# A change to a kernel

A Trainium2 kernel in raw Bass. Each change is traced through the code before it is run; then its result is given, and at the end why.

## The inputs

From the reference program:

~~~python
D_MODEL = 1024
BATCH = 1
SEQ = 256
DEPTH = 2
N_MIXERS = 2
HEAD_DIM = 64
N_Q_HEADS = D_MODEL // HEAD_DIM
N_KV_HEADS = N_Q_HEADS // 4
GQA_GROUP = N_Q_HEADS // N_KV_HEADS
WINDOW = 128
BLOCK = 128
ROT_DIM = HEAD_DIM // 4
ROPE_THETA = 500000.0
LRU_WIDTH = D_MODEL
LRU_BLOCKS = 4
LRU_BLOCK_W = LRU_WIDTH // LRU_BLOCKS
CONV_WIDTH = 4
CONV_LEFT = 2
LRU_C = 8.0
N_EXPERTS = 16
EXPERT_FF = D_MODEL
CAPACITY_FACTOR = 2
LN_EPS = 1e-5
ALPHA = (2 * DEPTH) ** 0.25
BETA = (8 * DEPTH) ** -0.25
N_ATTN_LAYERS = (DEPTH + 1) // 2
N_LRU_LAYERS = DEPTH // 2
GRID_W = 64
CTX_LEN = 256
DEEPNORM_ALPHA = (2 * DEPTH) ** 0.25
DEEPNORM_BETA = (8 * DEPTH) ** -0.25
LN_EPS_2 = 1e-6
N_EVEN = (DEPTH + 1) // 2
N_ODD = DEPTH // 2
GLA_HEADS = 4
GLA_DK = 64
GLA_DV = 128
GLA_QK_W = GLA_HEADS * GLA_DK
GLA_V_W = GLA_HEADS * GLA_DV
GLA_GATE_RANK = 16
GLA_TAU = 16.0
GLA_CHUNK = 64
MLA_HEADS = 8
MLA_NOPE = 64
MLA_ROPE = 32
MLA_V = 64
MLA_Q_RANK = 256
MLA_KV_RANK = 128
Q_BLOCK = 128
def setup_inputs(seed=0):
    out = dict(first_inputs(seed))
    for name, value in second_inputs(seed + 1).items():
        if name != "x":
            out[name + "_2"] = value
    return out
def setup_inputs(seed=0):
    import zlib
    import numpy as np
    out = dict(_drawn_inputs(seed))
    spreads = {}
    factors = {'attn_sink': 8.0,
     'lru_b_rgate': 8.0,
     'lru_b_igate': 8.0,
     'ctx_2': 3.227,
     'ada_b_2': 4.372,
     'gla_b_2': 7.516,
     'gla_norm_g_2': 8.0,
     'mla_q_norm_g_2': 8.0,
     'mla_w_uq_2': 3.756,
     'mla_kv_norm_g_2': 8.0,
     'sgu_b_2': 4.807}
    for name, (base, spread) in spreads.items():
        noise = np.random.default_rng([zlib.crc32(name.encode()), seed]).standard_normal(out[name].shape)
        drawn = base * np.exp(spread * noise) if base else spread * noise
        out[name] = __import__('jax').numpy.asarray(drawn.astype(out[name].dtype))
    for name, factor in factors.items():
        out[name] = (out[name] * factor).astype(out[name].dtype)
    return out
~~~

## The kernel

This version passes the check below. Parts that the changes do not touch are left out, as marked.

~~~python
from contextlib import ExitStack
import numpy as np
import concourse.bass as bass
from concourse import mybir
F32 = mybir.dt.float32
U32 = mybir.dt.uint32
F32R = mybir.dt.float32r
ACT = mybir.ActivationFunctionType
ALU = mybir.AluOpType
AX = mybir.AxisListType
P = 128
D = 1024
S = 256
H = S // P
T = D // P
# ... lines 16 to 18 left out
EPS_SECOND = 1e-6
UNIT = 4096
# ... lines 21 to 23 left out
NQ, NKV, HD = 16, 4, 64
GROUP = NQ // NKV
ROT = HD // 4
# ... lines 27 to 31 left out
PACK = P // CAP
# ... lines 33 to 43 left out
QR, KVR = 256, 128
CKR = KVR + MR
# ... lines 46 to 51 left out
C_GQ, C_GK, C_GV, C_LR, C_GG, C_CQ, C_CKV, C_KR, C_MG = 0, 256, 512, 1024, 1056, 1568, 1824, 1952, 1984
# ... lines 53 to 57 left out
STAGES = (("attention", "ln_mix_g", "ln_mix_b", 0), ("moe0", "ln_ffn_g", "ln_ffn_b", 0),
          ("recurrent", "ln_mix_g", "ln_mix_b", 1), ("moe1", "ln_ffn_g", "ln_ffn_b", 1),
          ("even", "post_ln_g_2", "post_ln_b_2", 0), ("odd", "post_ln_g_2", "post_ln_b_2", 1))
BEFORE = dict(zip([s[0] for s in STAGES], ["input"] + [s[0] for s in STAGES]))
EVEN_W = (("narrow", ((C_LR, 32), (C_CQ, QR + CKR))), ("qk", ((C_GQ, 512),)), ("v", ((C_GV, 512),)),
# ... lines 63 to 105 left out
    def tell(self, name, *events, by=1):
        self.count[name] = self.count.get(name, 0) + by
        for event in events:
            self.value[event] = (self.sem(name), self.count[name])
        return self.sem(name), by
    def after(self, *event):
        if self.counting:
            return self.value.get(event, (None, 0))
        return self.value[event]
    def now(self, name):
        return self.sem(name), self.count[name]
class Counted:
    def then_inc(self, sem, by):
        return self
# ... lines 120 to 124 left out
        self.engine, self.counting, self.passed = engine, counting, {}
# ... lines 126 to 129 left out
    def wait_ge(self, sem, value):
        if self.counting or value <= self.passed.get(id(sem), 0):
            return
        self.passed[id(sem)] = value
        self.engine.wait_ge(sem, value)
# ... lines 135 to 144 left out
        self.bn_stats, self.bn_aggr = pick(engine.bn_stats), pick(engine.bn_aggr)
# ... lines 146 to 160 left out
    def take(self, name, *dims, dt=F32):
        v = self.place(name, self.at, dims, dt)
        self.at += -(-int(np.prod(dims)) // 8) * 8
        return v
# ... lines 165 to 169 left out
def units():
    order, occupant, state = [], {}, {"slots": list(range(SLOTS)), "at": 0}
    def put(name, slot=None):
        if slot is None:
            slot = state["slots"][state["at"] % len(state["slots"])]
# ... lines 175 to 196 left out
    for layer in range(DEPTH):
# ... lines 198 to 200 left out
        for slot in turn[0:3]:
# ... lines 202 to 205 left out
        for slot in turn[5:7]:
# ... lines 207 to 217 left out
    for i, (name, _) in enumerate(EVEN_W):
# ... lines 219 to 225 left out
    for slot in range(TAIL_SLOT, SLOTS):
        occupant[slot] = "latents"
    for name, _ in ODD_W:
# ... lines 229 to 233 left out
class Program:
    def __init__(self, nc, sig, buf, dram, out, rows_dram, counting):
        self.nc, self.sig, self.B, self.d, self.out, self.rows_dram = nc, sig, buf, dram, out, rows_dram
        sig.counting, sig.count = counting, {}
# ... lines 238 to 255 left out
    def unit(self, name, c=512, t=T):
        slots, r = self.B.slot, self.B.slot_r
        at = {n: slot for n, slot, _ in self.B.units}
        shape = lambda ap: ap[:, 0:t * c].rearrange("p (t c) -> p t c", t=t)
        return shape(r[at[f"{name}_hi"]]), shape(r[at[name]])
    def plain(self, name):
        return self.B.slot[self.B.place_of[name]]
    def split_weights_scalar(self, name, n=UNIT):
        sig, a = self.sig, self.a
        raw, hi = self.plain(name), self.B.slot_r[self.B.place_of[f"{name}_hi"]]
        before = self.B.before_of[f"{name}_hi"]
        if before is not None:
            a.wait_ge(*sig.after("free", before))
        for i in range(4):
# ... lines 270 to 276 stand in the diff
        if name != "qkv2":
# ... lines 278 to 284 stand in the diff
            v.wait_ge(*sig.after("rounded", name, i))
            v.tensor_tensor(lo[:, c], raw[:, c], hi[:, c], ALU.subtract).then_inc(*sig.tell("weights_split", ("weights", name, i)))
# ... lines 287 to 292 stand in the diff
            pe.wait_ge(*sig.after("x", BEFORE[stage], half))
            for pair in range(T // 2):
                for t in (2 * pair, 2 * pair + 1):
                    o = (t % 2) * S + half * P
                    last = pe.transpose(banks[pair][:, o:o + P], x[:, half, t::T], self.B.ident)
                if half == 1:
                    last.then_inc(*sig.tell("tensor_turned", ("x_turned", stage, pair)))
    def split_x_scalar(self, stage, banks, hi):
        sig, a = self.sig, self.a
        for pair in range(T // 2):
            a.wait_ge(*sig.after("x_turned", stage, pair))
            a.copy(hi[:, 2 * pair:2 * pair + 2, :].rearrange("p a b -> p (a b)"), banks[pair]).then_inc(
                *sig.tell("x_rounded", ("x_rounded", stage, pair)))
    def split_x_vector(self, stage, banks, hi, lo):
        sig, v = self.sig, self.v
        for pair in range(T // 2):
            flat = lambda x: x[:, 2 * pair:2 * pair + 2, :].rearrange("p a b -> p (a b)")
            v.wait_ge(*sig.after("x_turned", stage, pair))
            v.wait_ge(*sig.after("x_rounded", stage, pair))
            v.tensor_tensor(flat(lo), banks[pair], flat(hi), ALU.subtract).then_inc(
                *sig.tell("x_split", ("features", stage, pair)))
    def out_product_tensor(self, stage, banks, y, y_event, names, free):
        sig, pe = self.sig, self.pe
        w = [self.plain(name).rearrange("p (t c) -> p t c", t=T) for name in names]
        for half in range(H):
            rows = slice(half * P, (half + 1) * P)
            for c in range(2):
                if free[2 * half + c] is not None:
                    pe.wait_ge(*sig.after(*free[2 * half + c]))
                pe.wait_ge(*sig.after("arrived", names[c]))
# ... lines 323 to 328 left out
    def norm_rows_scalar(self, stage):
        sig, a, d = self.sig, self.a, self.d
        _, gain, bias, i = next(s for s in STAGES if s[0] == stage)
        a.wait_ge(*sig.after("x", BEFORE[stage], 1))
        a.dma_start(self.B.gain, d[gain][i].partition_broadcast(P)).then_inc(*sig.tell("norm_rows", ("rows", stage), by=16))
        a.dma_start(self.B.bias, d[bias][i].partition_broadcast(P)).then_inc(*sig.tell("norm_rows", ("rows", stage), by=16))
    def stats_vector(self, stage, half, c):
        sig, v, B = self.sig, self.v, self.B
        v.wait_ge(*sig.after("summed", stage, half, c))
        v.bn_stats(B.stats[:, half, 6 * c:6 * c + 6], B.x[:, half, c * 512:(c + 1) * 512]).then_inc(
            *sig.tell("moments", ("moments", stage, half, c)))
    def norm_vector(self, stage, half, eps):
        sig, v, B = self.sig, self.v, self.B
        x = B.x[:, half, :]
        one = slice(half, half + 1)
# ... lines 344 to 353 left out
    def norm_pool(self, stage, half):
        sig, g, B = self.sig, self.g, self.B
        one = slice(half, half + 1)
        g.wait_ge(*sig.after("variance", stage, half))
        g.tensor_tensor(B.rstd[:, one], B.var[:, one], B.minus_half[:, 0:1], ALU.pow).then_inc(
            *sig.tell("deviation", ("deviation", stage, half)))
    def residual_vector(self, stage, banks):
        sig, v, x = self.sig, self.v, self.B.x
        for half in range(H):
# ... lines 363 to 370 left out
        sig, sp, d, B = self.sig, self.sp, self.d, self.B
        sp.dma_start(B.ident, d["k_ident"]).then_inc(*sig.tell("ident_loaded", ("ident",), by=16))
        x_rows = d["x"].rearrange("o (h p) d -> p (o h) d", p=P)
        for half in range(H):
            sp.dma_start(B.x[:, half, :], x_rows[:, half, :]).then_inc(*sig.tell(f"x{half}_loaded", ("x", "input", half), by=16))
        for name, slot, before in B.units:
# ... lines 377 to 391 left out
        for half in range(H):
# ... lines 393 to 396 left out
        sig, sp, d, B = self.sig, self.sp, self.d, self.B
# ... lines 398 to 439 left out
    def feature_pair(self, stage, name, w, cols, h, bank, width=P):
        sig, pe = self.sig, self.pe
# ... lines 442 to 449 left out
        sig, pe = self.sig, self.pe
# ... lines 451 to 463 left out
        sig, pe, B, K = self.sig, self.pe, self.B, self.B.bank
# ... lines 465 to 496 left out
        for half in range(H):
# ... lines 498 to 562 left out
    def rotate_heads_vector(self, part, at, heads):
        sig, v, B = self.sig, self.v, self.B
        view = B.qkv[:, :, at:at + heads * HD].rearrange("p h (n d) -> p h n d", d=HD)
        lo, hi = view[:, :, :, 0:ROT // 2], view[:, :, :, ROT // 2:ROT]
        tmp = [t[:, :, 0:heads, :] for t in B.rope_tmp]
# ... lines 568 to 579 left out
        sig, v, B, K = self.sig, self.v, self.B, self.B.bank
# ... lines 581 to 594 left out
        for c, half in ((2, 0), (2, 1), (0, 0), (0, 1)):
# ... lines 596 to 637 left out
    def attention_scalar(self):
        sig, a, B, K, d = self.sig, self.a, self.B, self.B.bank, self.d
# ... lines 640 to 658 left out
        for n in range(NQ + 3):
            if 1 <= n <= NQ:
# ... lines 661 to 664 left out
                for half in range(H):
                    a.activation(B.sm[i % 3][:, half, :], K[self.SCORE_BANKS[i % 2]][:, half * S:(half + 1) * S], ACT.Exp,
                                 scale=HD ** -0.5, bias=B.neg_max[:, i, half:half + 1],
                                 accum_out=B.total[:, i, half:half + 1]).then_inc(*sig.tell("exponentials"))
# ... lines 669 to 679 left out
    def attention_pool(self):
        sig, g, B, d = self.sig, self.g, self.B, self.d
# ... lines 682 to 687 left out
        for name, key, at in COLUMNS:
            a = d[key]
            names = " ".join(["a", "b", "c"][:len(a.shape) - 1])
            flat = a.rearrange(f"{names} (n k) -> ({names} n) k", k=P)
# ... lines 692 to 694 left out
        for half in range(H):
            self.norm_pool("attention", half)
    def modulation_tensor(self, layer, c):
        sig, pe, B = self.sig, self.pe, self.B
        w = self.plain(f"ada{layer}{c}").rearrange("p (t c) -> p t c", t=T)
        bank = B.bank[6 + c // 4][:, c % 4 * P:c % 4 * P + P]
# ... lines 701 to 707 left out
        sig, v, B = self.sig, self.v, self.B
# ... lines 709 to 716 left out
    def modulation_bias_pool(self, layer):
        sig, g, B = self.sig, self.g, self.B
        bias = self.d["ada_b_2"][layer].rearrange("(c j n) -> j c n", j=PACK, n=P)
# ... lines 720 to 724 left out
        sig, g, B = self.sig, self.g, self.B
# ... lines 726 to 730 left out
        for slot, r in ((0, 0), (1, 1)) if layer == 0 else ((2, 0),):
# ... lines 732 to 735 left out
        sig, v, B = self.sig, self.v, self.B
        v.wait_ge(*sig.after("modulation_loaded", layer))
        for slot in (0, 1) if layer == 0 else (2,):
# ... lines 739 to 748 left out
        sig, pe, B = self.sig, self.pe, self.B
        for _ in range(14):
# ... lines 751 to 778 left out
        for half in range(H):
            tokens(f"v0{half}", "ctx_kv", wk, 256, 256, half)
        yield
        for half in range(H):
# ... lines 783 to 790 left out
        for half in range(H):
# ... lines 792 to 822 left out
        sig, v, B = self.sig, self.v, self.B
        for _ in range(6):
# ... lines 825 to 829 left out
        for _ in range(6):
            yield
        v.wait_ge(*sig.after("ctx_loaded"))
        for half in range(H):
# ... lines 834 to 842 left out
        for half in range(H):
# ... lines 844 to 910 left out
        sig, a, B = self.sig, self.a, self.B
        for _ in range(14 + 4):
# ... lines 913 to 952 left out
        sig, g, B, d = self.sig, self.g, self.B, self.d
        self.modulation_store_pool(0)
        for _ in range(7):
# ... lines 956 to 959 left out
        for _ in range(7):
# ... lines 961 to 963 left out
        for _ in range(4 + 5):
# ... lines 965 to 969 left out
        sig, a = self.sig, self.a
# ... lines 971 to 975 left out
        sig, v = self.sig, self.v
# ... lines 977 to 979 left out
        sig, g = self.sig, self.g
# ... lines 981 to 983 left out
        sig, v = self.sig, self.v
        self.rms_vector(f"{who}_latent", ss, KVR)
        v.wait_ge(*sig.after("root_mean", f"{who}_latent"))
        for half in range(H):
# ... lines 988 to 990 left out
        sig, pe, B = self.sig, self.pe, self.B
        pe.wait_ge(*sig.after("latents_scaled", who))
        for half in range(H):
# ... lines 994 to 1002 left out
        pe, B = self.pe, self.B
# ... lines 1004 to 1013 left out
        sig, a = self.sig, self.a
# ... lines 1015 to 1018 left out
        a.activation(ti, ti, ACT.Exp, scale=-1.0).then_inc(*sig.tell("log_terms"))
        a.wait_ge(*sig.now("log_terms"))
        a.activation(ti, ti, ACT.Ln, bias=1.0).then_inc(*sig.tell("log_terms", ("log_terms", who, i)))
    def log_gates_vector(self, who, i, z, t):
        sig, v = self.sig, self.v
# ... lines 1024 to 1028 left out
        sig, pe, B, K = self.sig, self.pe, self.B, self.B.bank
        stage = f"moe{layer}"
# ... lines 1031 to 1035 left out
        for half in range(H):
            pe.wait_ge(*sig.after("x", BEFORE[stage], half))
        for half in range(H):
# ... lines 1039 to 1045 left out
        for half in range(H):
# ... lines 1047 to 1053 left out
        for half in range(H):
# ... lines 1055 to 1058 left out
        for half in range(H):
# ... lines 1060 to 1075 left out
        for half in range(H):
# ... lines 1077 to 1147 left out
    def experts_vector(self, layer, side):
        sig, v, B, K = self.sig, self.v, self.B, self.B.bank
        stage = f"moe{layer}"
# ... lines 1151 to 1165 left out
        for half in range(H):
# ... lines 1167 to 1173 left out
        for _ in range(CAP // 8):
# ... lines 1175 to 1188 left out
        for half in range(H):
# ... lines 1190 to 1193 left out
        for half in range(H):
# ... lines 1195 to 1203 left out
        for half in range(H):
# ... lines 1205 to 1207 left out
        for e in range(NE):
# ... lines 1209 to 1226 left out
            if r == PACK - 1:
                for half in range(H):
                    for c in range(2):
                        xsum = B.x[:, half, c * 512:(c + 1) * 512]
                        v.wait_ge(*sig.after("add", stage, half, c, grp))
                        if grp:
                            v.wait_ge(*sig.after("summed", stage, half, c, grp - 1))
                        v.tensor_tensor(xsum, xsum, K[(4, 0)[c]], ALU.add).then_inc(
# ... lines 1235 to 1239 left out
    def experts_scalar(self, layer, side):
        sig, a, B, K = self.sig, self.a, self.B, self.B.bank
        stage = f"moe{layer}"
# ... lines 1243 to 1247 left out
        for half in range(H):
            a.copy(B.x_high[:, half, :], B.x[:, half, :]).then_inc(*sig.tell("x_high", ("x_high", stage, half)))
        a.wait_ge(*sig.after("top_logit", stage))
        for half in range(H):
            a.activation(B.aff[:, half, :], K[4][:, half * NE:(half + 1) * NE], ACT.Exp, bias=B.top[:, half:half + 1],
                         accum_out=B.tot[:, half:half + 1]).then_inc(*sig.tell("affinity_exp", ("affinity_exp", stage)))
# ... lines 1254 to 1258 left out
        for e in range(NE):
# ... lines 1260 to 1273 left out
            if r == 0 and grp >= 2:
                a.wait_ge(*sig.after("add", stage, 1, 1, grp - 2))
# ... lines 1276 to 1278 left out
            next(side, None)
    def experts_pool(self, layer, side):
# ... lines 1281 to 1288 stand in the diff
    def recurrent_tensor(self):
        sig, pe, B, K = self.sig, self.pe, self.B, self.B.bank
        h = B.lru_hi, B.lru_lo
        for half in range(H):
# ... lines 1293 to 1300 left out
        def inputs(unit, job):
            w = self.unit(unit)
            for i in (0, 2):
                lru_free(job + i // 2)
                last = self.feature_pair("recurrent", unit, w, [i * P, (i + 1) * P], h, self.lru_bank(job + i // 2))
                last.then_inc(*sig.tell("projected", ("lru", unit, i), ("free", unit), ("free", f"{unit}_hi")))
        def gates(z, job):
            for unit, n in self.GATE_ORDER:
                w = self.plain(unit).rearrange("p (t c) -> p t c", t=2 * LB)
                lru_free(job)
                pe.wait_ge(*sig.after("arrived", unit))
# ... lines 1312 to 1317 left out
                last.then_inc(*sig.tell("gates_summed", ("gate", unit, z, n), ("free", unit)))
# ... lines 1319 to 1327 left out
    def rates_vector(self):
        sig, v, B = self.sig, self.v, self.B
# ... lines 1330 to 1332 left out
        v.tensor_scalar(sq, ex, 2.0, None, ALU.add).then_inc(*sig.tell("rates"))
# ... lines 1334 to 1353 left out
        sig, a, B = self.sig, self.a, self.B
# ... lines 1355 to 1357 left out
        a.activation(B.ex, B.ex, ACT.Exp, scale=-1.0).then_inc(*sig.tell("lam_steps", ("lam_exp",)))
    def recurrent_vector(self):
        sig, v, B, K = self.sig, self.v, self.B, self.B.bank
        lo = self.B.slot_r[B.place_of["lru2"]]
        raw, hi = self.plain("lru2"), self.B.slot_r[B.place_of["lru2_hi"]]
        v.wait_ge(*sig.after("arrived", "lru2"))
        for pair in range(T // 2):
            flat = lambda x: x[:, 2 * pair:2 * pair + 2, :].rearrange("p a b -> p (a b)")
# ... lines 1366 to 1424 left out
    def recurrent_scalar(self):
        sig, a, B, K = self.sig, self.a, self.B, self.B.bank
# ... lines 1427 to 1440 left out
        def gates(z, job):
            for unit, n in self.GATE_ORDER:
                bias, dst = ("b_r", B.R) if unit == "rgate" else ("b_i", B.I)
                a.wait_ge(*sig.after("gate", unit, z, n))
                if z == 1 and unit == "igate":
                    a.wait_ge(*sig.after("conv", 7))
                for ff in range(2):
                    f = 2 * n + ff
                    a.activation(dst[z][:, f, :], self.lru_bank(job)[:, ff * S:(ff + 1) * S], ACT.Sigmoid,
                                 bias=self.column(bias, z * 8 + f)).then_inc(
                        *sig.tell("lru_taken", ("lru_taken", job), ("sigmoid", unit, z, f)))
                job += 1
        def decays(z):
# ... lines 1454 to 1457 left out
            for f in range(0, T, 2):
                for g in (f, f + 1):
                    a.wait_ge(*sig.after("sigmoid", "rgate", z, g))
                    a.activation(B.a_buf[z][:, g, :], B.R[z][:, g, :], ACT.Exp, scale=B.decay[:, z * 8 + g:z * 8 + g + 1]).then_inc(
                        *sig.tell("decays", ("decay", z, g)))
                for g in (f, f + 1):
                    a.wait_ge(*sig.after("decay", z, g))
                    a.activation(B.R[z][:, g, :], B.R[z][:, g, :], ACT.Tanh, scale=B.growth[:, z * 8 + g:z * 8 + g + 1]).then_inc(
# ... lines 1466 to 1470 left out
        self.split_weights_scalar("lru0")
        inputs("lru3", 4, 2)
        self.split_weights_scalar("lru1")
# ... lines 1474 to 1481 left out
    def recurrent_pool(self):
        sig, g, B = self.sig, self.g, self.B
# ... lines 1484 to 1490 left out
        self.modulation_bias_pool(1)
        for half in range(H):
            self.norm_pool("recurrent", half)
    def modulated_tensor(self, stage, banks):
        sig, pe, B = self.sig, self.pe, self.B
        for half in range(H):
            pe.wait_ge(*sig.after("flat", stage, half))
            for pair in range(T // 2):
                for t in (2 * pair, 2 * pair + 1):
                    o = (t % 2) * S + half * P
# ... lines 1501 to 1522 stand in the diff
            for t in (2 * pair, 2 * pair + 1):
                v.tensor_scalar(lo[:, t, :], banks[pair][:, (t % 2) * S:(t % 2 + 1) * S], B.mod[:, slot, 1, t:t + 1],
                                B.mod[:, slot, 0, t:t + 1], ALU.mult, ALU.add).then_inc(*sig.tell("modulated", ("modulated", stage, pair)))
        for pair in range(T // 2):
            both = slice(2 * pair, 2 * pair + 2)
# ... lines 1528 to 1533 stand in the diff
        for pair in (1, 3):
            a.wait_ge(*sig.after("flat_turned", stage, pair))
            for t in (2 * pair, 2 * pair + 1):
                a.activation(lo[:, t, :], banks[pair][:, (t % 2) * S:(t % 2 + 1) * S], ACT.Identity, scale=B.mod[:, slot, 1, t:t + 1],
                             bias=B.mod[:, slot, 0, t:t + 1]).then_inc(*sig.tell("modulated_here", ("modulated", stage, pair)))
        for pair in range(T // 2):
# ... lines 1540 to 1553 stand in the diff
            for c in range(2):
                xs = x[:, half, c * 512:(c + 1) * 512]
                v.wait_ge(*sig.after("out_product", stage, half, c))
                if half:
                    v.wait_ge(*sig.after("summed", stage, 0, c))
                v.tensor_tensor(tmp[c], banks[2 * half + c], gate[:, c * 512:(c + 1) * 512], ALU.mult).then_inc(*sig.tell("gated_out"))
                v.wait_ge(*sig.now("gated_out"))
# ... lines 1561 to 1566 stand in the diff
        "scalar": ("lr", "cq", "ckr", "A", "+v", "L", "k", "A", "A", "+gg", "v", "A", "L", "L", "L", "+mg", "gg0", "gg2", "A", "A", "A",
                   "mg0", "mg2", "A"),
        "pool": ("L", "A")}
    def even_order(self, engine, run, split, linear, latent):
# ... lines 1571 to 1580 left out
        while running:
            for one in list(running):
                if next(one, "end") == "end":
                    running = [o for o in running if o is not one]
# ... lines 1585 to 1587 left out
    EVEN_OUT = (2, 3, 0, 1)
# ... lines 1589 to 1594 left out
    def even_free(self, job):
        sig, pe, i = self.sig, self.pe, self.EVEN_JOBS.index(job)
        if i >= 6:
            pe.wait_ge(*sig.after("even_taken", self.EVEN_JOBS[i - 6]))
        elif i >= 2:
            pe.wait_ge(*sig.after("modulated", "even", i - 2))
    def beside_free(self, job):
        sig, pe, i = self.sig, self.pe, self.EVEN_BESIDE.index(job)
# ... lines 1603 to 1605 left out
        sig, pe, i = self.sig, self.pe, self.LATENT_ORDER.index((kind, n))
# ... lines 1607 to 1611 left out
    def even_tensor(self):
        sig, pe, B, K = self.sig, self.pe, self.B, self.B.bank
        h = B.h_hi["even"], B.h_lo["even"]
        self.idle_products_tensor(K[5], 12)
        self.modulated_tensor("even", K)
        self.idle_products_tensor(K[5], 16)
        sizes = {name: sum(n for _, n in ranges) for name, ranges in EVEN_W}
        def run(job):
# ... lines 1620 to 1623 left out
            if job in ("cq", "ckr", "v"):
                c, n = {"cq": (32, QR), "ckr": (32 + QR, CKR), "v": (0, 512)}[job]
                for half in range(H):
                    self.even_free(f"{job}{half}")
                    last = self.token_half("even", name, w, c, n, h, half, self.even_bank(f"{job}{half}"))
                    last.then_inc(*sig.tell("projected", ("even", f"{job}{half}"), *free))
                return
            self.even_free(job)
            if job == "lr":
                last = self.feature_pair("even", name, w, [0], h, self.even_bank(job), width=2 * GR)
            else:
                c = 256 if job in ("k", "gg2", "mg2") else 0
                last = self.feature_pair("even", name, w, [c, c + P], h, self.even_bank(job))
            last.then_inc(*sig.tell("projected", ("even", job), *free))
        self.even_order("tensor", run, None, self.linear_tensor(), self.latent_tensor())
        self.out_product_tensor("even", [K[i] for i in self.EVEN_OUT], B.yT, lambda j: ("gla_y", j) if j < GH else ("mla_y", j - GH),
                                ("even_out0", "even_out1"), (("o_gla", 0), ("o_gla", 1), ("gla_y", 1), ("gla_y", 3)))
    def even_take(self, job):
        B, bank = self.B, self.even_bank(job)
# ... lines 1643 to 1649 left out
        dst = {"q": B.qT_gla, "k": B.kT_gla, "gg0": B.ggT[:, 0:2, :], "gg2": B.ggT[:, 2:4, :], "mg0": B.mgT[:, 0:2, :],
               "mg2": B.mgT[:, 2:4, :]}[job]
# ... lines 1652 to 1660 stand in the diff
                v.wait_ge(*sig.after("even", j))
                if j == "q":
                    v.tensor_scalar(*self.even_take(j), GK ** -0.5, None, ALU.mult).then_inc(*sig.tell("vector_moved", ("even_taken", j)))
# ... lines 1664 to 1679 stand in the diff
                    continue
                a.wait_ge(*sig.after("even", j))
                if j[0:2] in ("gg", "mg"):
                    a.activation(*self.even_take(j), ACT.Silu).then_inc(*sig.tell("scalar_moved", ("even_taken", j)))
                else:
# ... lines 1685 to 1694 stand in the diff
        for i in (0, 2):
            self.beside_free(f"gate{i}")
            pe.wait_ge(*sig.after("even_taken", "lr"))
            self.log_gates_tensor(self.beside_bank(f"gate{i}"), i, B.lrT).then_inc(*sig.tell("side_products", ("beside", f"gate{i}")))
# ... lines 1699 to 1702 left out
        for dd in range(2):
            for k in range(2):
# ... lines 1705 to 1708 left out
                r = slice(64 * k, 64 * k + 64)
                for i in range(2):
                    for half in range(H):
                        hs = slice(half * P, (half + 1) * P)
# ... lines 1713 to 1731 left out
        for half in range(H):
# ... lines 1733 to 1762 left out
        for _ in range(3):
# ... lines 1764 to 1767 left out
        for half in range(H):
# ... lines 1769 to 1775 left out
        sig, v, B, K = self.sig, self.v, self.B, self.B.bank
# ... lines 1777 to 1831 left out
        for _ in range(2):
# ... lines 1833 to 1858 left out
        for half in range(H):
# ... lines 1860 to 1863 left out
        for _ in range(3):
# ... lines 1865 to 1872 left out
        sig, a, B, K = self.sig, self.a, self.B, self.B.bank
# ... lines 1874 to 1877 left out
        a.activation(B.t_gla, B.t_gla, ACT.Exp, scale=-1.0).then_inc(*sig.tell("log_terms"))
        a.wait_ge(*sig.now("log_terms"))
        a.activation(B.t_gla, B.t_gla, ACT.Ln, bias=1.0).then_inc(*sig.tell("log_terms", ("log_terms", "even")))
# ... lines 1881 to 1898 left out
        for _ in range(2 + 6 + 1):
# ... lines 1900 to 1905 left out
        for _ in range(3):
# ... lines 1907 to 1915 left out
        sig, pe, B, K = self.sig, self.pe, self.B, self.B.bank
# ... lines 1917 to 1922 left out
        for half in range(H):
# ... lines 1924 to 1932 left out
        for half in range(H):
# ... lines 1934 to 2007 left out
        sig, v, B, K = self.sig, self.v, self.B, self.B.bank
# ... lines 2009 to 2013 left out
        for half in range(H):
# ... lines 2015 to 2078 left out
    def latent_scalar(self):
        sig, a, B, K = self.sig, self.a, self.B, self.B.bank
# ... lines 2081 to 2114 left out
        for n in range(NB + 4):
            if n < NB:
# ... lines 2117 to 2119 left out
                a.activation(B.pr[n % 3], self.latent_bank("s", n), ACT.Exp, scale=MSCALE, bias=B.lat_neg[:, n:n + 1],
                             accum_out=B.lat_tot[:, n:n + 1]).then_inc(*sig.tell("latent_exp", ("exp_lat", n)))
# ... lines 2122 to 2135 left out
        sig, v, B = self.sig, self.v, self.B
# ... lines 2137 to 2139 left out
        for half in range(H):
# ... lines 2141 to 2151 left out
    def odd_tensor(self):
# ... lines 2153 to 2158 left out
        for name, _ in ODD_W:
            w = self.unit(f"odd_{name}")
            for i in range(2):
                if job >= 8:
                    pe.wait_ge(*sig.after("odd_taken", job - 8))
                elif job >= 4:
                    pe.wait_ge(*sig.after("modulated", "odd", job - 4))
# ... lines 2166 to 2170 left out
                last.then_inc(*sig.tell("projected", ("odd", job), ("free", f"odd_{name}"), ("free", f"odd_{name}_hi")))
# ... lines 2172 to 2203 left out
        self.out_product_tensor("odd", [K[i] for i in self.ODD_OUT], B.yT_odd, lambda j: ("odd_y", j), ("odd_out0", "odd_out1"),
                                (("fc", 2), ("odd_y", 2), ("fc", 3), ("odd_y", 3)))
    ODD_OUT = (3, 4, 5, 6)
# ... lines 2207 to 2213 stand in the diff
        self.split_weights_vector("odd_su")
        self.split_weights_vector("odd_fg")
        self.split_weights_vector("odd_sg")
# ... lines 2217 to 2221 left out
        for i in range(H * NG):
            v.bn_stats(B.v_stats[:, i, :], part(i)).then_inc(*sig.tell("v_moments"))
        v.wait_ge(*sig.now("v_moments"))
        for i in range(H * NG):
            v.bn_aggr(B.v_mv[:, i, :], B.v_stats[:, i, :]).then_inc(*sig.tell("v_moments"))
        v.wait_ge(*sig.now("v_moments"))
        v.tensor_scalar(B.v_var, B.v_mv[:, :, 1], 1.0, EPS_SECOND, ALU.mult, ALU.add).then_inc(*sig.tell("v_variance", ("v_variance",)))
        v.wait_ge(*sig.after("v_deviation"))
        for i in range(H * NG):
            v.tensor_scalar(part(i), part(i), B.v_mv[:, i, 0:1], B.v_rs[:, i:i + 1], ALU.subtract, ALU.mult).then_inc(
# ... lines 2232 to 2241 left out
        for g in range(NG):
            y = B.yT_odd[:, NG + g, :]
            v.wait_ge(*sig.after("sgu_product", g))
            v.tensor_tensor(y.rearrange("p (h t) -> p h t", h=H), K[(7 + 2 * NG + g) % 8][:, 0:S].rearrange("p (h t) -> p h t", h=H),
                            B.sgu_b[:, g * P:(g + 1) * P].unsqueeze(1).to_broadcast([P, H, P]), ALU.add).then_inc(*sig.tell("sgu_steps"))
# ... lines 2247 to 2250 left out
            v.wait_ge(*sig.after("odd_taken", 8 + g // 2))
            v.tensor_tensor(y, y, B.sgT[:, g, :], ALU.mult).then_inc(*sig.tell("odd_y", ("odd_y", NG + g)))
# ... lines 2253 to 2258 stand in the diff
            a.dma_start(dst, src).then_inc(*sig.tell("odd_tables_loaded", ("odd_tables",), by=16))
        a.wait_ge(*sig.after("ada_stored", 1))
# ... lines 2261 to 2268 stand in the diff
        self.split_weights_scalar("odd_su")
        for job in (2, 3):
            a.wait_ge(*sig.after("odd", job))
            a.activation(B.v_odd[:, job - 2, :], K[(4 + job) % 8], ACT.Gelu).then_inc(*sig.tell("scalar_moved", ("odd_taken", job)))
        self.split_weights_scalar("odd_fg")
        for job in (4, 5):
            a.wait_ge(*sig.after("odd", job))
            a.activation(flat(B.uT[:, 2 * (job - 4):2 * (job - 4) + 2, :]), K[(4 + job) % 8], ACT.Gelu).then_inc(
                *sig.tell("scalar_moved", ("odd_taken", job)))
        self.split_weights_scalar("odd_sg")
        for job in (6, 7, 8, 9):
            dst = B.fgT if job < 8 else B.sgT
            a.wait_ge(*sig.after("odd", job))
            a.activation(flat(dst[:, job % 2 * 2:job % 2 * 2 + 2, :]), K[(4 + job) % 8], ACT.Silu).then_inc(
                *sig.tell("scalar_moved", ("odd_taken", job)))
        for g in range(0, NG, 2):
            a.wait_ge(*sig.after("fc_product", g))
            a.copy(B.fc[:, :, g * 2 * P:(g + 1) * 2 * P], K[(7 + 2 * g) % 8].rearrange("p (a b) -> p a b", a=H)).then_inc(
# ... lines 2287 to 2293 stand in the diff
            self.norm_pool("odd", half)
    def tensor_program(self):
# ... lines 2296 to 2318 left out
    def pool_program(self):
        sig, g, B = self.sig, self.g, self.B
        g.memset(B.minus_half, -0.5).then_inc(*sig.tell("minus_half", ("minus_half",)))
        g.dma_start(B.axial, self.d["k_axial"]).then_inc(*sig.tell("axial_loaded", ("axial",), by=16))
        g.wait_ge(*sig.after("minus_half"))
# ... lines 2324 to 2331 left out
def buffers(nc, ctx):
# ... lines 2333 to 2410 left out
    B.a_buf = [B.slot[B.place_of["decay_room"]].rearrange("p (a t s) -> p a t s", a=2, t=T)[:, z] for z in range(2)]
# ... lines 2412 to 2416 left out
    B.even_tmp = [M.place(f"even_tmp{i}", at + 512 * i, [512]) for i in range(2)]
    at = M.at
    B.vals, B.even_gate = M.take("gla_values", H, GH * GV), M.place("gate0", at, [D])
    B.ggT, B.lrT = M.take("ggT", GH, S), M.take("lrT", S)
    h_at = M.at
    B.h_hi, B.h_raw, B.h_lo = {}, {}, {}
    _, B.h_hi["even"] = M.take_both("even_h_hi", T, S)
    B.h_raw["even"], B.h_lo["even"] = M.take_both("even_h", T, S)
# ... lines 2425 to 2431 stand in the diff
    top = M.at
    B.z_gla, B.t_gla = M.take("gla_z", 4, S), M.take("gla_t", 4, S)
# ... lines 2434 to 2438 left out
    M.at = ring + TAIL_SLOT * UNIT
# ... lines 2440 to 2446 left out
    assert M.at <= ring + (SLOTS - 2) * UNIT
# ... lines 2448 to 2453 left out
    B.sgu, B.sgu_b, B.odd_gate = M.take("sgu", NG, P), M.take("sgu_b", NG * P), M.take("gate1", D)
# ... lines 2455 to 2488 left out
~~~

## The check

Each version is built for the chip and then run in the instruction-level simulator with its race detector on. The run must end, and the outputs must be finite and agree with the reference within bounds. A version can fail by a data race, a semaphore race, a deadlock, NaN or inf, wrong values, a read of memory that it has not written, or a refusal by the build. The simulator fills memory that was never written with NaN and refuses most reads of bytes that still belong to an earlier tile.

## Change 1, to the kernel above

~~~diff
--- before.py
+++ after.py
@@ -270,7 +270,7 @@
             c = slice(i * n // 4, (i + 1) * n // 4)
             a.wait_ge(*sig.after("arrived", name, i) if name == "qkv2" else sig.after("arrived", name))
             a.copy(hi[:, c], raw[:, c]).then_inc(*sig.tell("weights_rounded", ("rounded", name, i)))
-    def split_weights_vector(self, name, n=UNIT, rounded_here=False):
+    def split_weights_vector(self, name, n=UNIT, rounded_here=False, pieces=range(4)):
         sig, v = self.sig, self.v
         raw, hi = self.plain(name), self.B.slot_r[self.B.place_of[f"{name}_hi"]]
         lo = self.B.slot_r[self.B.place_of[name]]
@@ -278,7 +278,7 @@
             v.wait_ge(*sig.after("arrived", name))
         if rounded_here and self.B.before_of[f"{name}_hi"] is not None:
             v.wait_ge(*sig.after("free", self.B.before_of[f"{name}_hi"]))
-        for i in range(4):
+        for i in pieces:
             c = slice(i * n // 4, (i + 1) * n // 4)
             if rounded_here:
                 v.tensor_copy(hi[:, c], raw[:, c]).then_inc(*sig.tell("weights_rounded_here", ("rounded", name, i)))
@@ -287,6 +287,15 @@
     def idle_products_tensor(self, bank, n):
         for _ in range(n):
             self.pe.matmul(bank[:, 0:P], self.B.ident, self.B.ident, start=True, stop=True)
+    def split_weights_pool(self, name, n, pieces):
+        sig, g = self.sig, self.g
+        raw, hi = self.plain(name), self.B.slot_r[self.B.place_of[f"{name}_hi"]]
+        lo = self.B.slot_r[self.B.place_of[name]]
+        g.wait_ge(*sig.after("arrived", name))
+        for i in pieces:
+            c = slice(i * n // 4, (i + 1) * n // 4)
+            g.wait_ge(*sig.after("rounded", name, i))
+            g.tensor_tensor(lo[:, c], raw[:, c], hi[:, c], ALU.subtract).then_inc(*sig.tell("weights_split_here", ("weights", name, i)))
     def turn_x_tensor(self, stage, banks):
         sig, pe, x = self.sig, self.pe, self.B.x
         for half in range(H):
@@ -1281,8 +1290,17 @@
         for e in range(NE):
             for _ in range(3):
                 next(side, None)
-        for half in range(H):
-            self.norm_pool(f"moe{layer}", half)
+        stage = f"moe{layer}"
+        self.norm_pool(stage, 0)
+        if layer == 0:
+            self.norm_pool(stage, 1)
+            return
+        narrow = T * sum(n for _, n in EVEN_W[0][1])
+        self.split_weights_pool("even_narrow", narrow, (2,))
+        self.norm_pool(stage, 1)
+        self.flat_pool("even", 0)
+        self.split_weights_pool("even_narrow", narrow, (3,))
+        self.flat_pool("even", 1)
     GATE_ORDER = [(unit, n) for pair in ((0, 1), (2, 3)) for unit in ("rgate", "igate") for n in pair]
     def lru_bank(self, job):
         return self.B.bank[(4 + job) % 8]
@@ -1501,22 +1519,20 @@
                     last = pe.transpose(banks[pair][:, o:o + P], B.flat[:, half, t::T], B.ident)
                 if half == 1:
                     last.then_inc(*sig.tell("tensor_turned", ("flat_turned", stage, pair)))
-    def modulated_vector(self, stage, banks, slot, hi, lo):
+    def modulated_vector(self, stage, banks, slot, hi, lo, ahead=lambda: None):
         sig, v, B = self.sig, self.v, self.B
-        for half in range(H):
-            v.wait_ge(*sig.after("x", BEFORE[stage], half))
-            for c in range(2):
-                v.bn_stats(B.flat_stats[:, half, 6 * c:6 * c + 6], B.x[:, half, c * 512:(c + 1) * 512]).then_inc(*sig.tell("flat_moments"))
-            v.wait_ge(*sig.now("flat_moments"))
-            v.bn_aggr(B.flat_mv[:, half, :], B.flat_stats[:, half, :]).then_inc(*sig.tell("flat_moments", ("flat_mean", stage, half)))
-        for half in range(H):
-            v.wait_ge(*sig.after("flat_mean", stage, half))
-            v.tensor_scalar(B.flat_var[:, half:half + 1], B.flat_mv[:, half, 1:2], EPS_SECOND, None, ALU.add).then_inc(
-                *sig.tell("flat_variance", ("flat_variance", stage, half)))
-        for half in range(H):
-            v.wait_ge(*sig.after("flat_deviation", stage, half))
-            v.tensor_scalar(B.flat[:, half, :], B.x[:, half, :], B.flat_mv[:, half, 0:1], B.flat_rstd[:, half:half + 1],
-                            ALU.subtract, ALU.mult).then_inc(*sig.tell("flat", ("flat", stage, half)))
+        v.wait_ge(*sig.after("x", BEFORE[stage], 1))
+        for c in range(2):
+            v.bn_stats(B.flat_stats[:, 6 * c:6 * c + 6], B.x[:, 1, c * 512:(c + 1) * 512]).then_inc(*sig.tell("flat_moments"))
+        v.wait_ge(*sig.now("flat_moments"))
+        v.bn_aggr(B.flat_mv, B.flat_stats).then_inc(*sig.tell("flat_moments", ("flat_mean", stage)))
+        v.wait_ge(*sig.after("flat_mean", stage))
+        v.tensor_scalar(B.flat_var[:, 1:2], B.flat_mv[:, 1:2], EPS_SECOND, None, ALU.add).then_inc(
+            *sig.tell("flat_variance", ("flat_variance", stage, 1)))
+        v.wait_ge(*sig.after("flat_deviation", stage, 1))
+        v.tensor_scalar(B.flat[:, 1, :], B.x[:, 1, :], B.flat_mv[:, 0:1], B.flat_rstd[:, 1:2], ALU.subtract, ALU.mult).then_inc(
+            *sig.tell("flat", ("flat", stage, 1)))
+        ahead()
         v.wait_ge(*sig.after("modulation", 0 if stage == "even" else 1))
         for pair in (0, 2):
             v.wait_ge(*sig.after("flat_turned", stage, pair))
@@ -1528,6 +1544,22 @@
             v.wait_ge(*sig.after("h_rounded", stage, pair))
             v.tensor_tensor(self.B.h_lo[stage][:, both, :], lo[:, both, :], hi[:, both, :], ALU.subtract).then_inc(
                 *sig.tell("h_split", ("features", stage, pair)))
+    def flat_scalar(self, stage):
+        sig, a, B = self.sig, self.a, self.B
+        x, flat, mean, square = B.x[:, 0, :], B.flat[:, 0, :], B.flat_sum[:, 0:1], B.flat_sum[:, 1:2]
+        a.wait_ge(*sig.after("x", BEFORE[stage], 0))
+        a.activation(flat, x, ACT.Identity, accum_out=mean).then_inc(*sig.tell("flat_steps"))
+        a.wait_ge(*sig.now("flat_steps"))
+        a.activation(mean, mean, ACT.Copy, scale=-1.0 / D).then_inc(*sig.tell("flat_steps"))
+        a.wait_ge(*sig.now("flat_steps"))
+        a.activation(flat, x, ACT.Square, bias=mean, accum_out=square).then_inc(*sig.tell("flat_steps"))
+        a.wait_ge(*sig.now("flat_steps"))
+        a.activation(B.flat_var[:, 0:1], square, ACT.Copy, scale=1.0 / D, bias=EPS_SECOND).then_inc(
+            *sig.tell("flat_steps", ("flat_variance", stage, 0)))
+        a.wait_ge(*sig.after("flat_deviation", stage, 0))
+        a.activation(mean, mean, ACT.Copy, scale=B.flat_rstd[:, 0:1]).then_inc(*sig.tell("flat_steps"))
+        a.wait_ge(*sig.now("flat_steps"))
+        a.activation(flat, x, ACT.Identity, scale=B.flat_rstd[:, 0:1], bias=mean).then_inc(*sig.tell("flat_steps", ("flat", stage, 0)))
     def modulated_scalar(self, stage, banks, slot, hi, lo):
         sig, a, B = self.sig, self.a, self.B
         a.wait_ge(*sig.after("modulation", 0 if stage == "even" else 1))
@@ -1540,14 +1572,13 @@
             both = slice(2 * pair, 2 * pair + 2)
             a.wait_ge(*sig.after("modulated", stage, pair))
             a.copy(hi[:, both, :], lo[:, both, :]).then_inc(*sig.tell("h_rounded", ("h_rounded", stage, pair)))
-    def modulated_pool(self, stage):
+    def flat_pool(self, stage, half):
         sig, g, B = self.sig, self.g, self.B
-        for half in range(H):
-            one = slice(half, half + 1)
-            g.wait_ge(*sig.after("flat_variance", stage, half))
-            g.tensor_tensor(B.flat_rstd[:, one], B.flat_var[:, one], B.minus_half[:, 0:1], ALU.pow).then_inc(
-                *sig.tell("flat_deviation", ("flat_deviation", stage, half)))
-    def gated_residual_vector(self, stage, banks, gate, tmp):
+        one = slice(half, half + 1)
+        g.wait_ge(*sig.after("flat_variance", stage, half))
+        g.tensor_tensor(B.flat_rstd[:, one], B.flat_var[:, one], B.minus_half[:, 0:1], ALU.pow).then_inc(
+            *sig.tell("flat_deviation", ("flat_deviation", stage, half)))
+    def gated_residual_vector(self, stage, banks, gate, tmp, between=lambda: None):
         sig, v, x = self.sig, self.v, self.B.x
         v.wait_ge(*sig.after("gate_row", stage))
         for half in range(H):
@@ -1561,6 +1592,8 @@
                 v.scalar_tensor_tensor(xs, xs, ALPHA, tmp[c], ALU.mult, ALU.add).then_inc(*sig.tell("summed", ("summed", stage, half, c)))
                 self.stats_vector(stage, half, c)
             self.norm_vector(stage, half, EPS_SECOND)
+            if half == 0:
+                between()
     EVEN_ORDER = {
         "tensor": ("lr", "cq", "ckr", "q", "L", "k", "A", "A", "A", "v", "A", "gg0", "gg2", "A", "A", "A", "mg0", "mg2", "A"),
         "vector": ("cq", "ckr", "A", "+v", "L", "q", "A", "A", "+gg", "L", "L", "L", "v", "A", "A", "L", "+mg", "A", "A", "A"),
@@ -1652,9 +1685,9 @@
         return dst.rearrange("p a b -> p (a b)"), bank
     def even_vector(self):
         sig, v, B, K = self.sig, self.v, self.B, self.B.bank
-        self.modulated_vector("even", K, 0, B.h_hi["even"], B.h_raw["even"])
-        sizes = {name: sum(n for _, n in ranges) for name, ranges in EVEN_W}
-        self.split_weights_vector("even_narrow", T * sizes["narrow"])
+        narrow = T * sum(n for _, n in EVEN_W[0][1])
+        self.modulated_vector("even", K, 0, B.h_hi["even"], B.h_raw["even"],
+                              lambda: self.split_weights_vector("even_narrow", narrow, pieces=(0, 1)))
         self.split_weights_vector("even_qk")
         def run(job):
             for j in {"cq": ("cq1",), "ckr": ("ckr1",), "q": ("q",), "v": ("v1",)}.get(job, ()):
@@ -1664,16 +1697,17 @@
                 else:
                     v.tensor_copy(*self.even_take(j)).then_inc(*sig.tell("vector_moved", ("even_taken", j)))
         self.even_order("vector", run, self.split_weights_vector, self.linear_vector(), self.latent_vector())
-        self.gated_residual_vector("even", [K[i] for i in self.EVEN_OUT], B.even_gate, B.even_tmp)
+        self.gated_residual_vector("even", [K[i] for i in self.EVEN_OUT], B.even_gate, B.even_tmp,
+                                   lambda: self.split_weights_vector("odd_f"))
     def even_scalar(self):
         sig, a, B, K = self.sig, self.a, self.B, self.B.bank
+        self.split_weights_scalar("even_narrow", T * sum(n for _, n in EVEN_W[0][1]))
+        self.split_weights_scalar("even_qk")
+        self.flat_scalar("even")
         self.norm_rows_scalar("even")
         for dst, key in ((B.reset, "k_reset"), (B.tri, "k_tri")):
             a.dma_start(dst, self.d[key]).then_inc(*sig.tell("chunk_tables_loaded", ("chunk_tables",), by=16))
         self.modulated_scalar("even", K, 0, B.h_hi["even"], B.h_raw["even"])
-        sizes = {name: sum(n for _, n in ranges) for name, ranges in EVEN_W}
-        self.split_weights_scalar("even_narrow", T * sizes["narrow"])
-        self.split_weights_scalar("even_qk")
         def run(job):
             for j in {"lr": ("lr",), "cq": ("cq0",), "ckr": ("ckr0",), "k": ("k",), "v": ("v0",)}.get(job, (job,)):
                 if job == "q":
@@ -1685,10 +1719,11 @@
                     a.copy(*self.even_take(j)).then_inc(*sig.tell("scalar_moved", ("even_taken", j)))
         self.even_order("scalar", run, self.split_weights_scalar, self.linear_scalar(), self.latent_scalar())
     def even_pool(self):
-        self.modulated_pool("even")
         self.even_order("pool", None, None, self.linear_pool(), self.latent_pool())
-        for half in range(H):
-            self.norm_pool("even", half)
+        self.norm_pool("even", 0)
+        self.flat_pool("odd", 0)
+        self.norm_pool("even", 1)
+        self.flat_pool("odd", 1)
     LINEAR_STEPS = [(step, dd) for step in range(NCH) for dd in range(2)]
     def linear_tensor(self):
         sig, pe, B, K = self.sig, self.pe, self.B, self.B.bank
@@ -2207,7 +2242,6 @@
     def odd_vector(self):
         sig, v, B, K = self.sig, self.v, self.B, self.B.bank
         self.modulated_vector("odd", K, 2, B.h_hi["odd"], B.h_raw["odd"])
-        self.split_weights_vector("odd_f")
         self.split_weights_vector("odd_sv")
         v.wait_ge(*sig.after("odd", 1))
         v.tensor_copy(B.fT[:, 2:4, :].rearrange("p a b -> p (a b)"), K[5]).then_inc(*sig.tell("vector_moved", ("odd_taken", 1)))
@@ -2253,6 +2287,9 @@
         self.gated_residual_vector("odd", [K[i] for i in self.ODD_OUT], B.odd_gate, B.odd_tmp)
     def odd_scalar(self):
         sig, a, B, K, d = self.sig, self.a, self.B, self.B.bank, self.d
+        self.split_weights_scalar("odd_f")
+        self.split_weights_scalar("odd_sv")
+        self.flat_scalar("odd")
         self.norm_rows_scalar("odd")
         for dst, src in ((B.dft_n, d["k_dft_n"]), (B.dft_c, d["k_dft_c"]), (B.sgu, d["sgu_w_2"][0].rearrange("g t s -> t g s")),
                          (B.sgu_b, d["sgu_b_2"][0].rearrange("g t -> (g t)").partition_broadcast(P))):
@@ -2261,8 +2298,6 @@
         a.dma_start(B.odd_gate, self.rows_dram[1][0, 2 * D:3 * D].partition_broadcast(P)).then_inc(
             *sig.tell("gate1_row_loaded", ("gate_row", "odd"), by=16))
         self.modulated_scalar("odd", K, 2, B.h_hi["odd"], B.h_raw["odd"])
-        self.split_weights_scalar("odd_f")
-        self.split_weights_scalar("odd_sv")
         flat = lambda ap: ap.rearrange("p a b -> p (a b)")
         a.wait_ge(*sig.after("odd", 0))
         a.copy(flat(B.fT[:, 0:2, :]), K[4]).then_inc(*sig.tell("scalar_moved", ("odd_taken", 0)))
@@ -2287,7 +2322,6 @@
                 *sig.tell("scalar_moved", ("fc", g)))
     def odd_pool(self):
         sig, g, B = self.sig, self.g, self.B
-        self.modulated_pool("odd")
         g.wait_ge(*sig.after("v_variance"))
         g.tensor_tensor(B.v_rs, B.v_var, B.minus_half[:, 0:H * NG], ALU.pow).then_inc(*sig.tell("v_deviation", ("v_deviation",)))
         for half in range(H):
@@ -2425,7 +2459,7 @@
     B.state = [[M.place(f"state{dd}{i}", h_at + 512 * (2 * dd + i), [2, 2 * GV]) for i in range(2)] for dd in range(2)]
     B.att = [M.place(f"att{dd}", h_at + 2048 + 1024 * dd, [4, 2 * P]) for dd in range(2)]
     flat_at = M.at
-    B.flat_stats, B.flat_mv = M.take("flat_stats", H, 12), M.take("flat_mv", H, 2)
+    B.flat_stats, B.flat_mv, B.flat_sum = M.take("flat_stats", 12), M.take("flat_mv", 2), M.take("flat_sum", 2)
     B.flat_rstd, B.flat_var, B.flat = M.take("flat_rstd", H), M.take("flat_var", H), M.take("flat", H, D)
     M.at = flat_at
     B.bT = M.take("bT", 4, S)
~~~

### Trace

1. Hunks in order.
- `split_weights_vector` gains `pieces`; the loop runs over it.
- `split_weights_pool` is new: Pool subtracts `hi` from `raw` into `lo`, on semaphore `weights_split_here`.
- `experts_pool`: layer 1 interleaves `norm_pool`, narrow pieces 2 and 3, and `flat_pool("even", …)`.
- `modulated_vector`: half 1 only, then `ahead()`; `flat_stats` and `flat_mv` lose their half dimension.
- `flat_scalar` is new: half 0 statistics and normalisation on ScalarE, semaphore `flat_steps`.
- `flat_pool` replaces `modulated_pool`, one half per call.
- `gated_residual_vector` gains `between`, called after half 0.
- `even_vector`, `even_scalar`, `even_pool`, `odd_vector`, `odd_scalar`, `odd_pool`: splits and flat work move earlier.
- Buffers: `flat_sum` added, two buffers narrowed.

2. Weight pieces. `EVEN_W[0][1]` is (1024,32), (1568,416), since QR + CKR = 256 + 160. The width is 448, so `narrow` = 8·448 = 3584 and a piece is 896 columns, exactly two t rows. Vector does pieces 0 and 1: [0:896], [896:1792]. Pool does 2 and 3: [1792:2688], [2688:3584]. All four are covered once, and each event `("weights", "even_narrow", i)` is told once. Here Pool and Vector incrementing one semaphore would make its counts ambiguous; Pool uses `weights_split_here`, Vector `weights_split`, so each counter has one engine. The PE waits are in left-out lines 442 to 449 and 451 to 463 and their form is not seen; the events keep their names.

3. Is the in-place subtraction safe? `lo` and `raw` share the place. Pool first waits `("arrived", name)` and `("rounded", name, i)`, and the rounding copy on ScalarE reads the same columns of `raw`. That orders ScalarE's read before Pool's write. The operands are SBUF only, so the ban on GpSimd in PSUM is not touched; the Trainium skill allows elementwise work there, only slower.

4. Does Pool's new order deadlock in moe1? Pool: norm 0, narrow 2, norm 1, flat 0, narrow 3, flat 1. Narrow 2 needs ScalarE's third copy. ScalarE, after `experts_scalar`, starts `split_weights_scalar("even_narrow", …)`, waiting only on arrival and on `free` of the previous `hi` occupant; previously `norm_rows_scalar` waited for x half 1 first, which would have closed a cycle, but it now stands after `flat_scalar`. Then Vector's norm of half 1 obtains its deviation from Pool. Flat 0 needs x half 0 and ScalarE past `even_qk`. Flat 1 needs Vector's variance, which needs x half 1, which needs only norm 1. Vector then waits `("flat_deviation", stage, 1)`, behind narrow 3, whose copy is already done. Vector's `ahead()` comes after that and nothing earlier waits for it. The chain is acyclic provided the slots are freed by earlier work; the slot table is in left-out lines. The old code needed the narrow split before any even product, and `modulated_tensor` frees no unit in its printed lines.

5. Same question for the odd stage. Pool: norm even 0, flat odd 0, norm even 1, flat odd 1. Flat odd 0 waits for ScalarE, which first splits `odd_f` and `odd_sv`. Could a slot wait for x even half 1? If the occupant is `even_out0` or `even_out1`, it is freed by PE's out product. PE's bank waits there are `("o_gla", 0), ("o_gla", 1), ("gla_y", 1), ("gla_y", 3)`, none from the residual. So PE completes half 1 without Vector's residual, the slots free, the loads arrive, ScalarE proceeds. Vector's `between` waits for `rounded` of `odd_f` and sits before half 1, likewise independent of it. The release point of "latents" is not printed; nothing shown ties it to x.

6. `flat_scalar` arithmetic. Sum of 1024 values → mean; Copy with scale −1/1024 gives −mean; Square with bias −mean and accumulation gives the sum of squared deviations; Copy with scale 1/1024 and bias 1e-6 gives variance + eps. Pool raises to −0.5. −mean·rstd becomes the bias, and Identity gives x·rstd − mean·rstd. This equals Vector's (x − mean)·rstd. ACTIVATE computes func(scale·in + bias) with pointer or immediate scale and bias, and an accumulator output, as the Trainium skill states. The accumulator starting fresh is shown by the attention Exp, whose `total` column goes through the same `accum_out`.

7. Same-engine hazards in `flat_scalar`. Each dependent step up to the fourth is preceded by `a.wait_ge(*sig.now("flat_steps"))`. The fourth step reads `square` after the wait. The next touch of `mean` follows `flat_deviation`, which Pool gives after `flat_variance`. The final Identity waits again. The last write carries `("flat", stage, 0)`, and PE waits `("flat", stage, half)`, now on two semaphores with one incrementing engine each.

8. Half 1 on Vector. `bn_aggr(B.flat_mv, B.flat_stats)` is [P,2] from [P,12], the shape of the former slices. `flat_mv[:, 1:2]` is the variance, `[:, 0:1]` the mean. `flat_var` and `flat_rstd` keep columns 0 and 1: column 0 belongs to ScalarE and Pool, column 1 to Vector and Pool. No byte is shared between halves.

9. Space. Before: 24 + 8 + 8 + 8 = 48 words ahead of `flat`. After: 12→16, then 8, 8, 8, 8 = 48. The layout end is unchanged.

10. Aliasing with `flat` during the even tail. `M.at = flat_at` puts `bT` (1024 words) there, and `z_gla` after it. Flat half 0 spans words 48 to 1071, so it touches `bT` and the first 48 words from `top`. ScalarE's odd write now comes after x even half 0, not half 1. Out product half 0 consumes every `gla_y` and `mla_y` event, so the linear work that reads `bT` lies upstream of x half 0. `even_tmp`, `gate0` and `vals` lie before `flat_at`. Where `yT` lies is not printed, so its use in out product half 1 cannot be compared with this write.

11. Aliasing during moe1's tail: ScalarE writes flat after x moe1 half 0, while half 1 is unfinished. Whether an expert buffer shares those words is in left-out lines; nothing printed shows it.

12. x itself: ScalarE reads `B.x[:, 0, :]` after its event; the next writer of half 0 is the following residual, behind PE's out product, behind `flat`. Ordered. `odd_vector` lost `split_weights_vector("odd_f")`, replaced by `between`, which runs once since only the even call passes it.

13. Weighing: no printed line gives a fault. The riskiest access is the early odd write of flat half 0 over even-stage memory, ordered by `a.wait_ge(*sig.after("x", BEFORE[stage], 0))`; next is Pool's interleaving of flat odd 0 before norm even 1. The forecast is a pass, with hidden placement as the remaining doubt (a data race, or failing that a hang).

Verdict before the run: it passes the check (chance of passing: 75 in 100).

### Result

The version failed with a data race.

~~~text
PsumBankConflict: PSUM bank conflict (core 0): PE WRITE(bank0) and the earlier DVE READ(bank0) both use PSUM bank 0, partitions 0-31, and nothing orders them: the earlier instruction is DVE instruction #857 and engine PE is only synchronized with DVE instructions through #852.
Prior Instruction I-8238 : DVE TensorTensor wait:S[out_product]>=11 out=[dt.float32@even_tmp0_181_set:[[512, 128], [1, 512]]] in=[dt.float32@bank0_set:[[512, 128], [1, 512]], dt.float32@gate0_184_set:[[1024, 128], [1, 512]]] op=AluOpType.mult  update:S[gated_out]++1
Current Instruction I-6024 :  PE Matmult wait:S[flat_steps]>=12 out=[dt.float32@bank0_set:[[512, 128], [1, 128]]] in=[dt.float32@ident_50_set:[[128, 128], [1, 128]], dt.float32@flat_202_set:[[2048, 128], [8, 128]]] start_tensor_calc=True stop_tensor_calc=True is_transpose=True tile_size=(128, 128) tile_position=(0, 0) 
~~~

## Trying a fix

DVE #857 reads bank 0 into `even_tmp0`. `EVEN_OUT = (2, 3, 0, 1)` makes it the half 1, c 0 product of the even residual. PE then writes bank 0 in `modulated_tensor("odd")`, pair 0, released by `flat_steps` 12: six steps per stage, twice. The new `flat_scalar` needs only x of half 0, so `("flat", "odd", 0)` no longer implies half 1's reads. PE knows DVE through #852; the four `odd_f` subtractions in `between` fit #853 to #856. Bank 1, c 1, is equally open. PE must wait until banks 0 and 1 are read; `("summed", "even", 1, c)` follows each read. Waiting at the transposes keeps half 0's statistics early. The even stage is covered: Pool runs `norm_pool(stage, 1)` before `flat_pool("even", 0)`.

~~~diff
--- before.py
+++ after.py
@@ -1514,4 +1514,7 @@
         for half in range(H):
             pe.wait_ge(*sig.after("flat", stage, half))
+            if stage == "odd" and half == 0:
+                for c in range(2):
+                    pe.wait_ge(*sig.after("summed", BEFORE[stage], 1, c))
             for pair in range(T // 2):
                 for t in (2 * pair, 2 * pair + 1):
~~~

Each sum waits for its `gated_out` multiplication, so PE overwrites banks 0 and 1 only after both reads; half 0's reads of banks 2 and 3 already precede `flat`. No cycle arises: the sums need PE's earlier out product and the `odd_f` rounding, neither behind the odd transposes. No space or increment is added. The run had already passed the early `flat` write, which leaves later odd aliasing as the smaller doubt. A pass is likely. Chance of passing: 86 in 100.

The patched version passed the check.

The run confirms the order of PE's transposes behind Vector's reads; the patched version was not run on a chip. This cures the fault. It orders slightly more than the fault asks: pair 0 needs only the c 0 sum. Pairs 2 and 3 of half 0 need neither sum, though in this order they stand behind pair 1 on PE. That the even stage is covered rests on `norm_vector` and the end of `experts_vector`, both partly left out, and no run tested that claim alone.

## Why change 1 failed

Two engines must not be in one PSUM bank × quadrant without an order between them; the message and the Trainium skill give this rule. Before the change, `modulated_vector` told both `flat` events on Vector after waiting for x of both halves, hence after the reads. A chip could be harmed: `PSUM_COLLISION` and wrong reads on overlap, or an overwritten out product if PE came first (not run).

The trace in hindsight. Steps 10 to 12 followed the earlier `flat` into SBUF buffers and `B.x` only. Step 10 says "ScalarE's odd write now comes after x even half 0, not half 1", the right fact, but never asks what PE does once that event is told. Step 7 notes that "PE waits `("flat", stage, half)`" and stops at counter ownership. Step 13 took `a.wait_ge(*sig.after("x", BEFORE[stage], 0))` as the closing line, which orders nothing of half 1. Its sentence "no printed line gives a fault" is false, and the access that failed was PE's write to PSUM, not the write of `flat` that it called the riskiest.

The printed code pointed to the fault: `pe.transpose(banks[pair][:, o:o + P], ...)`, `K` as banks in `odd_vector`, `EVEN_OUT` and the `gated_residual_vector` loop. The call in `odd_tensor` is left out, but PE has to fill the banks that Vector reads. The waits on both halves in the removed Vector loop were never listed as PSUM guards.

The hang fears of steps 4 and 5 did not materialise in the patched version. The word sums of step 9 and the piece count of step 2 recount correctly.

To carry over. When an event is moved so that it follows less work than before, list the PSUM banks that the dropped work still reads or writes. Then check that each access by another engine to the same bank and quadrant, which the event used to hold back, is still ordered behind that work.
